# A change to a kernel

A Trainium2 kernel in Tile for eight cores. Each change is traced through the code before it is run; then its result is given, and at the end why.

## The inputs

From the reference program:

~~~python
D_MODEL = 1024
BATCH = 1
SEQ = 256
DEPTH = 2
MIX_WIDTH = D_MODEL
DA_WIDTH = MIX_WIDTH // 2
SC_WIDTH = MIX_WIDTH // 4
LRU_WIDTH = MIX_WIDTH - DA_WIDTH - SC_WIDTH
DA_HEAD_DIM = 64
DA_HEADS = DA_WIDTH // (2 * DA_HEAD_DIM)
Q_BLOCK = 128
NUM_BUCKETS = 32
MAX_DISTANCE = 128
SUBLN_EPS = 1e-5
SC_KERNEL = 3
LRU_BLOCKS = 4
LRU_BLOCK = LRU_WIDTH // LRU_BLOCKS
LRU_CONV = 4
LRU_C = 8.0
D_FF = 2816
RMS_EPS = 1e-6
NEG_INF = -1e30
IN_SPLIT_WIDTHS = (DA_WIDTH, DA_WIDTH, DA_WIDTH,
                   SC_WIDTH, SC_WIDTH, SC_WIDTH,
                   LRU_WIDTH, LRU_WIDTH)
IN_WIDTH = sum(IN_SPLIT_WIDTHS)
IN_SPLIT_POINTS = tuple(int(v) for v in np.cumsum(IN_SPLIT_WIDTHS)[:-1])
kernel_name = "hymba_diffattn_shortconv_rglru_macaron"
~~~

The reference program's inputs, by name, type and shape, before any split over the cores:

~~~text
x: bfloat16 [1, 256, 1024]
rel_bias: bfloat16 [32, 8]
ffn1_norm: bfloat16 [2, 1024]
ffn1_gate: bfloat16 [2, 1024, 2816]
ffn1_up: bfloat16 [2, 1024, 2816]
ffn1_down: bfloat16 [2, 2816, 1024]
mix_norm: bfloat16 [2, 1024]
w_in: bfloat16 [2, 1024, 2816]
w_out: bfloat16 [2, 1024, 1024]
lam_q1: bfloat16 [2, 64]
lam_k1: bfloat16 [2, 64]
lam_q2: bfloat16 [2, 64]
lam_k2: bfloat16 [2, 64]
subln_gain: bfloat16 [2, 128]
sc_conv_w: bfloat16 [2, 3, 256]
lru_conv_w: bfloat16 [2, 4, 256]
lru_conv_b: bfloat16 [2, 256]
lru_wa: bfloat16 [2, 4, 64, 64]
lru_ba: bfloat16 [2, 4, 64]
lru_wx: bfloat16 [2, 4, 64, 64]
lru_bx: bfloat16 [2, 4, 64]
lru_lambda: bfloat16 [2, 256]
ffn2_norm: bfloat16 [2, 1024]
ffn2_gate: bfloat16 [2, 1024, 2816]
ffn2_up: bfloat16 [2, 1024, 2816]
ffn2_down: bfloat16 [2, 2816, 1024]
final_norm: bfloat16 [1024]
~~~

## The kernel

This version passes the check below. Lines that stand in the diff are not repeated here, as marked.

~~~python
import math
import ml_dtypes
import numpy as np
import concourse.bass as bass
from concourse import mybir
D, S, DFF, NL = 1024, 256, 2816, 2
NC = 8
F = DFF // NC
FT = [(0, 128), (128, 128), (256, 96)]
KT = 8
C8 = ("core_a", "core_b", "hbm")
C4 = ("core_a", "core_b")
A = mybir.AluOpType
AF = mybir.ActivationFunctionType
BF = mybir.dt.bfloat16
F32 = mybir.dt.float32
I32 = mybir.dt.int32
AX = mybir.AxisListType
WM = 576
def input_shard_spec():
    s = {}
    for n in ("ffn1", "ffn2"):
        s[n + "_gate"] = (None, None, C8)
        s[n + "_up"] = (None, None, C8)
        s[n + "_down"] = (None, C8, None)
    s["w_out"] = (None, None, C8)
    s["rel_bias"] = (None, C4)
    s["lru_wa"] = (None, C4, None, "hbm")
    s["lru_wx"] = (None, C4, None, "hbm")
    s["lru_ba"] = (None, C4, "hbm")
    s["lru_bx"] = (None, C4, "hbm")
    s["lru_lambda"] = (None, C8)
    s["lru_conv_w"] = (None, None, C4)
    s["lru_conv_b"] = (None, C4)
    s["sc_conv_w"] = (None, None, C8)
    s["subln_gain"] = (None, "hbm")
    return s
def _bucket_onehot():
    n = np.maximum(np.arange(384) * -1 + 382 - 127, 0)
    nf = np.maximum(n, 1).astype(np.float32)
    large = 16 + (np.log(nf / np.float32(16)) / np.float32(math.log(8)) * np.float32(16)).astype(np.int32)
    large = np.minimum(large, 31)
    b = np.where(n < 16, n, large)
    u = 382 - np.arange(384)
    oh = np.zeros((33, 384), np.float32)
    for w in range(384):
        oh[32 if u[w] < 127 else b[w], w] = 1.0
    return oh.astype(ml_dtypes.bfloat16)
def kernel(tc, ins, outs):
    nc = tc.nc
    out = outs[0]
    V, SC, PE, GP, SP = nc.vector, nc.scalar, nc.tensor, nc.gpsimd, nc.sync
    eye = np.eye(128, dtype=np.float32)
    consts_np = np.concatenate([eye, eye[::-1], np.ones((128, 128), np.float32)], axis=1).astype(ml_dtypes.bfloat16)
    consts_d = nc.inline_tensor(consts_np, name="k_consts")
    oh_d = nc.inline_tensor(_bucket_onehot(), name="k_onehot")
    eyef_d = nc.inline_tensor(eye, name="k_eyef")
    tbl_d = nc.dram_tensor("k_bias_tbl", [2, 384], BF)
    pools = []
    def pool(name, **kw):
        p = (tc.psum_pool if kw.pop("psum", False) else tc.sbuf_pool)(name=name, **kw)
        pools.append(p)
        return p.__enter__()
    P = pool("persist", bufs=1)
    X = pool("xch", bufs=1)
    W = pool("wffn", bufs=3)
    T = pool("tmp", bufs=2)
    PG = pool("ps_gu", bufs=4, psum=True)
    PD = pool("ps_dn", bufs=2, psum=True)
    PM = pool("ps_ms", bufs=2, psum=True)
    def pt(shape, dt, name):
        return P.tile(shape, dt, name=name)
    spid = SP.partition_id()
# ... lines 74 to 79 stand in the diff
    LAST = ORDER[-1]
    a2a, agx, agy, ags = {}, {}, {}, {}
    for f, l in ORDER:
        for h in range(2):
            key = (f, l, h)
            if f == "mix":
                agy[key] = X.tile([128, NC, 128], BF, name=f"agy_{l}{h}")
            else:
                a2a[key] = X.tile([128, NC, 128], BF, name=f"a2a_{f}{l}{h}")
            agx[key] = X.tile([128, NC, 128], BF, name=f"agx_{f}{l}{h}")
            ags[key] = X.tile([128, NC, 1], F32, name=f"ags_{f}{l}{h}")
    allb = list(a2a.values()) + list(agx.values()) + list(agy.values()) + list(ags.values())
    ccm = tc.collective(replica_groups=[list(range(8))], shared_outs=[b[:] for b in allb], sems=len(allb))
    cc = ccm.__enter__()
    msm = tc.manual_schedule()
    msm.__enter__()
    semi = iter(cc.sems)
    def bcast(dst, src, **pat):
        s = next(semi)
        inc = cc.remote_dma_broadcast_einops(dst[:], src, remote_sem=s, **pat)
        cc.wait_inc(s, inc, acquire=[dst[:]])
    def gather(dst, src):
        bcast(dst, src, repeat="R p f -> S p R f")
    def alltoall(dst, src):
        bcast(dst, src, rearrange="R p S f -> S p R f")
    xr_ = ins["x"][0]
    xin = [pt([128, D], BF, f"xin{h}") for h in range(2)]
    consts = pt([128, 384], BF, "consts")
    ident, antid, ones = consts[:, 0:128], consts[:, 128:256], consts[:, 256:384]
# ... lines 109 to 146 stand in the diff
    relb = pt([33, 2], BF, "relb")
# ... lines 148 to 167 stand in the diff
    SP.dma_start(out=wax[:, :, 32:64], in_=ins["lru_wx"].rearrange("l o i j -> i (l o) j"))
    SP.dma_start(out=prow[0:8, :], in_=ins["lru_conv_w"].rearrange("l k c -> (l k) c"))
    SP.dma_start(out=prow[8:10, :], in_=ins["lru_conv_b"][:, :])
    SP.dma_start(out=prow[10:12, :], in_=ins["subln_gain"][:, :])
    SP.dma_start(out=prow[12:18, 0:32], in_=ins["sc_conv_w"].rearrange("l k c -> (l k) c"))
    SP.dma_start(out=prow[18:20, 0:32], in_=ins["lru_lambda"][:, :])
    SP.dma_start(out=prow[20:22, 0:32], in_=ins["lru_ba"].rearrange("l o c -> (l o) c"))
    SP.dma_start(out=prow[20:22, 32:64], in_=ins["lru_bx"].rearrange("l o c -> (l o) c"))
# ... lines 176 to 191 stand in the diff
    gown = {k: pt([128, 1], F32, f"gown_{k[0]}{k[1]}") for k in ORDER[1:]}
    xsg = {}
    def rms(s1, tag):
        r = T.tile([128, 1], F32, name="r", tag="r" + tag)
        GP.tensor_tensor(out=r[:], in0=s1[:], in1=neghalf[:], op=A.pow)
        return r
    def sum_stat(buf, c, tag):
        tot = T.tile([128, 1], F32, name="tot", tag="tot" + tag)
        V.tensor_reduce(out=tot[:], in_=buf[:].rearrange("p r o -> p (r o)"), axis=AX.X, op=A.add)
        s1 = T.tile([128, 1], F32, name="s1", tag="s1" + tag)
        V.tensor_scalar(out=s1[:], in0=tot[:], scalar1=c / D, scalar2=c * 1e-6, op0=A.mult, op1=A.add)
        return s1
# ... lines 204 to 218 stand in the diff
        i = ORDER.index(nxt)
        if i + 1 < len(ORDER):
            n2 = ORDER[i + 1]
            nx = T.tile([128, 128], F32, name="xsg", tag=f"xsg{h}")
            GP.tensor_scalar(out=nx[:], in0=xs, scalar1=gown[n2][:, 0:1], scalar2=None, op0=A.mult)
            xsg[h] = nx
    def ffn(f, l, h, x, s1f, state):
        key = (f, l, h)
        w, wd = wgu[f, l], wdn[f, l]
        last = (f, l) == LAST
        yield 0.0
        G = PG.tile([128, F], F32, name="G", tag="gu")
# ... lines 231 to 247 stand in the diff
            rT = PM.tile([128, 128], F32, name="rT", tag="ms")
# ... lines 249 to 275 stand in the diff
                PE.matmul(rd[:], ident, b[:, r, :], start=(r == 0), stop=(r == NC - 1))
# ... lines 277 to 283 stand in the diff
        V.tensor_tensor(out=xf[:], in0=rd[:], in1=rTs[:], op=A.add)
        xo = T.tile([128, 128], BF, name="xo", tag="xo")
        V.tensor_tensor(out=xo[:], in0=xf[:], in1=fnb[:], op=A.mult)
        gather(agx[key], xo[:])
        sqf = T.tile([128, 128], F32, name="sqf", tag="sqf")
        so = T.tile([128, 1], F32, name="so", tag="so")
        SC.activation(out=sqf[:], in_=xf[:], func=AF.Square, accum_out=so[:])
        gather(ags[key], so[:])
        yield 9.3
        s1 = sum_stat(ags[key], 1.0, "n")
        rf = rms(s1, "n")
        yield 9.6
        res = T.tile([128, D], BF, name="res", tag="res")
        bf_ = agx[key][:].rearrange("p r c -> p (r c)")
# ... lines 298 to 303 stand in the diff
    x0, s10 = [], []
    for h in range(2):
        sqx = T.tile([128, D], BF, name="sqx", tag="sqx")
        ss = T.tile([128, 1], F32, name="ss0", tag="ss0")
        SC.activation(out=sqx[:], in_=xin[h][:], func=AF.Square, accum_out=ss[:])
        s1 = pt([128, 1], F32, f"s10_{h}")
        V.tensor_scalar(out=s1[:], in0=ss[:], scalar1=4.0 / D, scalar2=4e-6, op0=A.mult, op1=A.add)
        s10.append(s1)
        xg = pt([128, KT, 128], BF, f"xg{h}")
        for j in range(2):
            tp = PG.tile([128, 4, 128], BF, name="tp", tag="gu")
            for k in range(4):
                PE.transpose(tp[:, k, :], xin[h][:, 128 * (4 * j + k):128 * (4 * j + k) + 128], ident)
            V.tensor_tensor(out=xg[:, 4 * j:4 * j + 4, :], in0=tp[:], in1=gcol[:, 4 * j:4 * j + 4].unsqueeze(2).to_broadcast([128, 4, 128]), op=A.mult)
        x0.append(xg)
    def prep0():
        yield 3.0
        gp2 = PM.tile([128, 48], BF, name="gp2", tag="ms")
        PE.transpose(gp2[:], gn[:], ident[0:48, 0:48])
        V.tensor_copy(out=gcol[:, 16:48], in_=gp2[:, 16:48])
        for k in ORDER[1:]:
            V.tensor_copy(out=gown[k][:], in_=gcol[:, bass.ds(vpid + GC[k], 1)])
        for h in range(2):
            op_ = PM.tile([128, 128], BF, name="op_", tag="ms")
            PE.transpose(op_[:], xown[:, h, :], ident)
            V.tensor_copy(out=xres[:, 128 * h:128 * h + 128], in_=op_[:])
            nx = T.tile([128, 128], F32, name="xsg", tag=f"xsg{h}")
            V.tensor_scalar(out=nx[:], in0=op_[:], scalar1=gown[ORDER[1]][:, 0:1], scalar2=None, op0=A.mult)
            xsg[h] = nx
    pc = pt([64, 40], F32, "pc")
    pcb = pt([64, 2], BF, "pcb")
    sp4 = pt([32, NL], F32, "sp4")
    nsp4 = pt([32, NL], F32, "nsp4")
    nl = pt([128, NL], F32, "nl")
    sg = pt([64, NL], F32, "sg")
    wg4, bgh, scd = [], [], []
    def prep1():
        yield 5.0
        pps = PM.tile([64, 40], BF, name="pps", tag="ms")
        PE.transpose(pps[:], prow[:], ident[0:40, 0:40])
        V.tensor_copy(out=pc[:], in_=pps[:])
        V.tensor_copy(out=pcb[:], in_=pps[:, 8:10])
        tps = PM.tile([2, 384], F32, name="tps", tag="ms")
# ... lines 347 to 355 stand in the diff
        u1 = pt([32, NL], F32, "u1")
        cr = pt([32, NL], F32, "cr")
        rec = pt([32, NL], F32, "rec")
        lnu = pt([32, NL], F32, "lnu")
        lmb = pc[0:32, 18:20]
        V.tensor_scalar(out=ab[:], in0=lmb, scalar1=-1.0, scalar2=None, op0=A.mult)
        V.tensor_tensor(out=ab[:], in0=ab[:], in1=lmb, op=A.max)
        SC.activation(out=ex[:], in_=ab[:], func=AF.Exp, scale=-1.0)
        V.tensor_scalar(out=u1[:], in0=ex[:], scalar1=1.0, scalar2=None, op0=A.add)
        V.tensor_scalar(out=cr[:], in0=u1[:], scalar1=-1.0, scalar2=None, op0=A.add)
        V.tensor_tensor(out=cr[:], in0=ex[:], in1=cr[:], op=A.subtract)
        V.reciprocal(out=rec[:], in_=u1[:])
        V.tensor_tensor(out=cr[:], in0=cr[:], in1=rec[:], op=A.mult)
        lp = pt([128, 2, NL, 64], F32, "lp")
        V.tensor_tensor(out=lp[:, 0], in0=lamt[:, 0], in1=lamt[:, 1], op=A.mult)
        V.tensor_tensor(out=lp[:, 1], in0=lamt[:, 2], in1=lamt[:, 3], op=A.mult)
        ls = pt([128, 2, NL], F32, "ls")
        V.tensor_reduce(out=ls[:], in_=lp[:], axis=AX.X, op=A.add)
        SC.activation(out=ls[:], in_=ls[:], func=AF.Exp)
        SC.activation(out=lnu[:], in_=u1[:], func=AF.Ln)
        V.tensor_tensor(out=nl[:], in0=ls[:, 1, :], in1=ls[:, 0, :], op=A.subtract)
        for l in range(NL):
            li = 0.8 - 0.6 * math.exp(-0.3 * l)
            V.tensor_scalar(out=nl[:, l:l + 1], in0=nl[:, l:l + 1], scalar1=-li, scalar2=None, op0=A.add)
            V.tensor_scalar(out=sg[:, l:l + 1], in0=pc[:, 10 + l:11 + l], scalar1=1.0 - li, scalar2=None, op0=A.mult)
        V.tensor_tensor(out=lnu[:], in0=lnu[:], in1=cr[:], op=A.add)
        V.tensor_scalar(out=ab[:], in0=lmb, scalar1=-1.0, scalar2=0.0, op0=A.mult, op1=A.max)
        V.tensor_tensor(out=lnu[:], in0=lnu[:], in1=ab[:], op=A.add)
        V.tensor_scalar(out=sp4[:], in0=lnu[:], scalar1=4.0, scalar2=None, op0=A.mult)
        V.tensor_scalar(out=nsp4[:], in0=lnu[:], scalar1=-4.0, scalar2=None, op0=A.mult)
        yield 6.0
        for l in range(NL):
            yield 6.0 + l
            w = pt([64, 4, 96], BF, f"wg4_{l}")
            wraw = pt([64, 96], BF, f"wraw_{l}")
            GP.tensor_copy(out=wraw[:, 0:64], in_=wax[:, l, :])
            V.tensor_copy(out=wraw[:, 64:96], in_=consts[0:64, bass.ds(vhf * 32, 32)])
            for k in range(4):
                V.tensor_scalar(out=w[:, k, :], in0=wraw[:], scalar1=pc[:, 4 * l + k:4 * l + k + 1], scalar2=None, op0=A.mult)
            wg4.append(w)
            bp = PM.tile([96, 1], F32, name="bp", tag="ms")
            PE.matmul(bp[:], wraw[:], pcb[:, l:l + 1], start=True, stop=True)
            b1 = pt([96, 1], F32, f"b1_{l}")
            V.tensor_scalar(out=b1[0:64], in0=bp[0:64], scalar1=pc[0:64, 20 + l:21 + l], scalar2=0.5, op0=A.add, op1=A.mult)
            V.tensor_copy(out=b1[64:96], in_=bp[64:96])
            bgh.append(b1)
            s = pt([32, 3, 32], BF, f"scd_{l}")
            for k in range(3):
                V.tensor_scalar(out=s[:, k, :], in0=consts[0:32, 0:32], scalar1=pc[0:32, 12 + 3 * l + k:13 + 3 * l + k], scalar2=None, op0=A.mult)
            scd.append(s)
    mst = []
    def mix_state(l):
        st = dict(za=[], v=[], lxs=pt([64, 3 + S], BF, f"lxs{l}"), hs=pt([32, S], F32, f"hs{l}"), cx=pt([32, 2 + S], BF, f"cx{l}"))
        GP.memset(st["lxs"][:, 0:3], 0.0)
        GP.memset(st["cx"][:, 0:2], 0.0)
        mst.append(st)
    def mixer(l, h, x, s1f, state):
        key = ("mix", l, h)
        w = wmx[l]
        o0 = 128 * h
        yield 0.0
        if h == 0:
            mix_state(l)
            V.tensor_scalar(out=w[:, :, 0:128], in0=w[:, :, 0:128], scalar1=0.125, scalar2=None, op0=A.mult)
        st = mst[l]
# ... lines 421 to 448 stand in the diff
        for m in range(2):
            PE.matmul(LL[m][:], antid, bm[:, m, 256 - nk:256], start=True, stop=False)
        for bk in range(nb):
# ... lines 452 to 566 stand in the diff
        for i, (f, l) in enumerate(ORDER):
            off = OFF[i] if h else 0.0
            gen = mixer(l, h, x, s1f, None) if f == "mix" else ffn(f, l, h, x, s1f, None)
            for dt in gen:
                yield t + off + dt
            t += DUR[f]
            key = (f, l, h)
            x = agx[key]
            if i + 1 < len(ORDER):
# ... lines 576 to 586 stand in the diff
        t = next(g, None)
        if t is not None:
            heap.append((t, i))
    while heap:
        heap.sort()
        t, i = heap.pop(0)
        t = next(gens[i], None)
        if t is not None:
            heap.append((t, i))
    msm.__exit__(None, None, None)
    ccm.__exit__(None, None, None)
    for p in reversed(pools):
        p.__exit__(None, None, None)
~~~

## The check

Each version is built for the chip and then run in the instruction-level simulator with its race detector on. The run must end, and the outputs must be finite and agree with the reference within bounds. A version can fail by a data race, a semaphore race, a deadlock, NaN or inf, wrong values, a read of memory that it has not written, or a refusal by the build. The simulator fills memory that was never written with NaN and refuses most reads of bytes that still belong to an earlier tile. Tile gives a tile its slot at its first write; tiles of one tag take their slots in the order in which the code first writes them, while other ready work may be reordered; a deadlock over slots is found when the kernel is built.

## Change 1, to the kernel above

~~~diff
--- before.py
+++ after.py
@@ -74,6 +74,8 @@
     sh = SP.snap(spid // 2)
     vpid = V.partition_id()
     vhf = V.snap(vpid % 2)
+    apid = SC.partition_id()
+    ahf = SC.snap(apid % 2)
     ORDER = []
     for l in range(NL):
         ORDER += [("ffn1", l), ("mix", l), ("ffn2", l)]
@@ -109,38 +111,62 @@
     gn = pt([48, 128], BF, "gn")
     GN = ("ffn1_norm", "mix_norm", "ffn2_norm")
     wgu, wdn, wmx, wo = {}, {}, {}, {}
-    def load_gu(f, l, split=False):
-        t = W.tile([128, KT, 2 * F], BF, name=f"wgu_{f}{l}", tag="wgu")
+    from concourse.mybir import DependencyClass, DependencyInfo, DependencyReason
+    loads = []
+    def queue(cost, fn):
+        loads.append((cost, fn))
+    def issue(budget, after=None):
+        first = True
+        while loads and budget > 0:
+            cost, fn = loads.pop(0)
+            ins_ = fn()
+            if first and after is not None:
+                tc.add_manual_dep(ins_.ins, after.ins.name, DependencyInfo(DependencyClass.Sync, DependencyReason.SCHED_ONLY), reason="load pacing")
+            first = False
+            budget -= cost
+    def qload(cost, out, in_):
+        queue(cost, lambda: SP.dma_start(out=out, in_=in_))
+    def load_gu(f, l):
+        def first():
+            t = W.tile([128, KT, 2 * F], BF, name=f"wgu_{f}{l}", tag="wgu")
+            wgu[f, l] = t
+            return t
         g = ins[f + "_gate"][l].rearrange("(k p) c -> p k c", p=128)
         u = ins[f + "_up"][l].rearrange("(k p) c -> p k c", p=128)
         for base, src in ((0, g), (F, u)):
             for k in range(0, KT, 2):
-                SP.dma_start(out=t[:, k:k + 2, base:base + F], in_=src[:, k:k + 2, :])
-        wgu[f, l] = t
+                def go(base=base, src=src, k=k):
+                    t = wgu[f, l] if (f, l) in wgu else first()
+                    return SP.dma_start(out=t[:, k:k + 2, base:base + F], in_=src[:, k:k + 2, :])
+                queue(0.54, go)
     def load_dn(f, l):
-        t = W.tile([128, 3, D], BF, name=f"wdn_{f}{l}", tag="wdn")
         d = ins[f + "_down"][l]
         for i, (o, n) in enumerate(FT):
-            SP.dma_start(out=t[0:n, i, :], in_=d[o:o + n, :])
-        wdn[f, l] = t
+            def go(i=i, o=o, n=n):
+                if (f, l) not in wdn:
+                    wdn[f, l] = W.tile([128, 3, D], BF, name=f"wdn_{f}{l}", tag="wdn")
+                return SP.dma_start(out=wdn[f, l][0:n, i, :], in_=d[o:o + n, :])
+            queue(0.75, go)
     def load_mx(l):
         t = pt([128, KT, WM], BF, f"wmx_{l}")
         w = ins["w_in"][l].rearrange("(k p) c -> p k c", p=128)
-        sl = lambda o, src, n: SP.dma_start(out=t[:, :, o:o + n], in_=w[:, :, src])
+        sl = lambda o, src, n, c: qload(c, t[:, :, o:o + n], w[:, :, src])
+        for o, base in ((0, 0), (128, 512)):
+            for j in range(2):
+                qload(0.73, t[:, 4 * j:4 * j + 4, o:o + 128], w[:, 4 * j:4 * j + 4, bass.ds(base + sh * 128, 128)])
+        sl(512, bass.ds(2304 + sh * 64, 64), 64, 0.73)
+        for j in range(3):
+            sl(256 + 32 * j, bass.ds(1536 + 256 * j + spid * 32, 32), 32, 0.45)
+        sl(256 + 96, bass.ds(2560 + spid * 32, 32), 32, 0.45)
         for j in range(2):
-            for o, base in ((0, 0), (128, 512), (384, 1024)):
-                SP.dma_start(out=t[:, 4 * j:4 * j + 4, o:o + 128], in_=w[:, 4 * j:4 * j + 4, bass.ds(base + sh * 128, 128)])
-        sl(512, bass.ds(2304 + sh * 64, 64), 64)
-        for j in range(3):
-            sl(256 + 32 * j, bass.ds(1536 + 256 * j + spid * 32, 32), 32)
-        sl(256 + 96, bass.ds(2560 + spid * 32, 32), 32)
+            qload(0.73, t[:, 4 * j:4 * j + 4, 384:512], w[:, 4 * j:4 * j + 4, bass.ds(1024 + sh * 128, 128)])
         wmx[l] = t
     def load_wo(l):
         t = pt([128, NC, 128], BF, f"wo_{l}")
         w = ins["w_out"][l]
-        SP.dma_start(out=t[0:64, :, :], in_=w[0:512, :].rearrange("(r p) c -> p r c", p=64))
-        SP.dma_start(out=t[64:96, :, :], in_=w[512:768, :].rearrange("(r p) c -> p r c", p=32))
-        SP.dma_start(out=t[96:128, :, :], in_=w[768:1024, :].rearrange("(r p) c -> p r c", p=32))
+        qload(0.73, t[0:64, :, :], w[0:512, :].rearrange("(r p) c -> p r c", p=64))
+        qload(0.36, t[64:96, :, :], w[512:768, :].rearrange("(r p) c -> p r c", p=32))
+        qload(0.36, t[96:128, :, :], w[768:1024, :].rearrange("(r p) c -> p r c", p=32))
         wo[l] = t
     neghalf = pt([128, 1], F32, "neghalf")
     V.memset(neghalf[:], -0.5)
@@ -148,20 +174,24 @@
     V.memset(relb[:], -1.0e30)
     prow = pt([40, 64], BF, "prow")
     V.memset(prow[:], 0.0)
+    warm = pt([128, 512], BF, "warm")
+    V.memset(warm[:], 1.0)
     SP.dma_start(out=xin[0][:], in_=xr_[0:128, :])
     SC.dma_start(out=consts[:], in_=consts_d[:, :])
     SC.dma_start(out=gn[0:16, :], in_=ins[GN[0]].rearrange("l (k p) -> (l k) p", p=128))
+    SP.dma_start(out=xin[1][:], in_=xr_[128:256, :])
     load_gu("ffn1", 0)
-    SP.dma_start(out=xin[1][:], in_=xr_[128:256, :])
+    load_dn("ffn1", 0)
+    issue(100)
     for i in (1, 2):
         SC.dma_start(out=gn[16 * i:16 * i + 16, :], in_=ins[GN[i]].rearrange("l (k p) -> (l k) p", p=128))
-    load_dn("ffn1", 0)
     xown = pt([128, 2, 128], BF, "xown")
     SP.dma_start(out=xown[:], in_=xr_.rearrange("(h p) d -> p h d", p=128)[:, :, bass.ds(spid * 128, 128)])
-    load_mx(0)
     oh = pt([33, 384], BF, "oh")
     wax = pt([64, NL, 64], BF, "wax")
     lamt = pt([128, 4, NL, 64], BF, "lamt")
+    load_mx(0)
+    issue(2.9)
     SP.dma_start(out=relb[0:32, :], in_=ins["rel_bias"][:, :])
     SP.dma_start(out=oh[:], in_=oh_d[:, :])
     SP.dma_start(out=wax[:, :, 0:32], in_=ins["lru_wa"].rearrange("l o i j -> i (l o) j"))
@@ -176,16 +206,17 @@
     for i, n in enumerate(("lam_q1", "lam_k1", "lam_q2", "lam_k2")):
         SP.dma_start(out=lamt[:, i, :, :], in_=ins[n].rearrange("(o l) d -> o l d", o=1).to_broadcast([128, NL, 64]))
     bm = pt([128, 2, 256], BF, "bm")
-    def load_rest():
-        load_wo(0)
-        load_gu("ffn2", 0)
-        load_dn("ffn2", 0)
-        load_gu("ffn1", 1)
-        load_dn("ffn1", 1)
-        load_mx(1)
-        load_wo(1)
+    issue(100)
+    load_wo(0)
+    load_gu("ffn2", 0)
+    load_dn("ffn2", 0)
+    load_gu("ffn1", 1)
+    load_dn("ffn1", 1)
+    load_mx(1)
+    load_wo(1)
     eyef = pt([128, 128], F32, "eyef")
     fnb = pt([128, 128], BF, "fnb")
+    BUDGET = 1.8
     gcol = pt([128, 48], F32, "gcol")
     GC = {("ffn1", 0): 0, ("ffn1", 1): 8, ("mix", 0): 16, ("mix", 1): 24, ("ffn2", 0): 32, ("ffn2", 1): 40}
     xres = pt([128, S], F32, "xres")
@@ -204,15 +235,16 @@
     def update(rd, h, key, nxt, g0):
         xs = xres[:, 128 * h:128 * h + 128]
         xo = T.tile([128, 128], BF, name="xo", tag="xo")
-        V.scalar_tensor_tensor(out=xo[:], in0=rd[:], scalar=gown[nxt][:, 0:1], in1=xsg[h][:], op0=A.mult, op1=A.add)
+        xi = V.scalar_tensor_tensor(out=xo[:], in0=rd[:], scalar=gown[nxt][:, 0:1], in1=xsg[h][:], op0=A.mult, op1=A.add)
         gather(agx[key], xo[:])
+        issue(BUDGET, xi)
         V.tensor_tensor(out=xs, in0=rd[:], in1=xs, op=A.add)
-        yield g0 + 0.3
+        yield g0 + 0.4
         sq = T.tile([128, 128], BF, name="sq", tag="sq")
         SC.activation(out=sq[:], in_=xs, func=AF.Square)
         st = PM.tile([128, 1], F32, name="st", tag="ms")
         PE.matmul(st[:], sq[:], ones[:, 0:1], start=True, stop=True)
-        yield g0 + 0.6
+        yield g0 + 0.65
         so = T.tile([128, 1], F32, name="so", tag="so")
         SC.copy(out=so[:], in_=st[:])
         gather(ags[key], so[:])
@@ -231,17 +263,17 @@
         U = PG.tile([128, F], F32, name="U", tag="gu")
         for k in range(KT):
             PE.matmul(G[:], x[:, k, :], w[:, k, 0:F], start=(k == 0), stop=(k == KT - 1))
-        yield 0.8
+        yield 0.7
         s1 = s1f()
         rh = rms(s1, "n")
         r2 = T.tile([128, 1], F32, name="r2", tag="r2")
         V.reciprocal(out=r2[:], in_=s1[:])
-        yield 1.3
+        yield 1.45
         for k in range(KT):
             PE.matmul(U[:], x[:, k, :], w[:, k, F:2 * F], start=(k == 0), stop=(k == KT - 1))
         th = T.tile([128, F], F32, name="th", tag="th")
         SC.activation(out=th[:], in_=G[:], func=AF.Tanh, scale=rh[:, 0:1])
-        yield 1.9
+        yield 2.2
         mm_ = T.tile([128, F], F32, name="mm_", tag="mm_")
         V.scalar_tensor_tensor(out=mm_[:], in0=th[:], scalar=1.0, in1=G[:], op0=A.add, op1=A.mult)
         if last:
@@ -249,27 +281,32 @@
             PE.transpose(rT[:], xres[:, 128 * h:128 * h + 128], eyef[:])
             rTs = pt([128, 128], F32, f"rTs{h}")
             SC.copy(out=rTs[:], in_=rT[:])
-        yield 2.5
+        yield 2.9
         hh = T.tile([128, F], BF, name="hh", tag="hh")
         hT = T.tile([128, 3, 128], BF, name="hT", tag="hT")
-        for i, (o, n) in enumerate(FT):
-            V.scalar_tensor_tensor(out=hh[:, o:o + n], in0=mm_[:, o:o + n], scalar=r2[:, 0:1], in1=U[:, o:o + n], op0=A.mult, op1=A.mult)
-        for i, (o, n) in enumerate(FT):
-            tp = PM.tile([128, 128], BF, name="hTp", tag="ms")
-            PE.transpose(tp[0:n, :], hh[:, o:o + n], ident)
-            SC.copy(out=hT[0:n, i, :], in_=tp[0:n, :])
+        tp = PM.tile([128, 3, 128], BF, name="hTp", tag="ms")
+        for a_, b_ in ((0, 128), (128, F)):
+            V.scalar_tensor_tensor(out=hh[:, a_:b_], in0=mm_[:, a_:b_], scalar=r2[:, 0:1], in1=U[:, a_:b_], op0=A.mult, op1=A.mult)
         yield 3.2
+        PE.transpose(tp[:, 0, :], hh[:, 0:128], ident)
+        SC.copy(out=hT[:, 0, :], in_=tp[:, 0, :])
+        PE.transpose(tp[:, 1, :], hh[:, 128:256], ident)
+        PE.transpose(tp[0:96, 2, :], hh[:, 256:F], ident)
+        SC.copy(out=hT[:, 1, :], in_=tp[:, 1, :])
+        SC.copy(out=hT[0:96, 2, :], in_=tp[0:96, 2, :])
+        yield 3.8
         Dp = [PD.tile([128, 512], F32, name="Dp", tag="dn") for _ in range(2)]
         for i, (o, n) in enumerate(FT):
             for j in range(2):
                 PE.matmul(Dp[j][:], hT[0:n, i, :], wd[0:n, i, 512 * j:512 * j + 512], start=(i == 0), stop=(i == 2))
-        yield 4.4
+        yield 5.2
         pay = T.tile([128, NC, 128], BF, name="pay", tag="pay")
         SC.copy(out=pay[:, 0:4, :], in_=Dp[0][:].rearrange("p (r c) -> p r c", r=4))
-        V.tensor_copy(out=pay[:, 4:8, :], in_=Dp[1][:].rearrange("p (r c) -> p r c", r=4))
+        pi = V.tensor_copy(out=pay[:, 4:8, :], in_=Dp[1][:].rearrange("p (r c) -> p r c", r=4))
         b = a2a[key]
         alltoall(b, pay[:])
-        yield 7.0
+        issue(BUDGET, pi)
+        yield 7.5
         rd = PM.tile([128, 128], F32, name="rd", tag="ms")
         for r in range(NC):
             if last:
@@ -277,7 +314,7 @@
             else:
                 PE.matmul(rd[:], b[:, r, :], ident, start=(r == 0), stop=(r == NC - 1))
         if not last:
-            yield from update(rd, h, key, ORDER[ORDER.index((f, l)) + 1], 7.5)
+            yield from update(rd, h, key, ORDER[ORDER.index((f, l)) + 1], 8.1)
             return
         yield 7.5
         xf = T.tile([128, 128], F32, name="xf", tag="xf")
@@ -298,6 +335,9 @@
         V.tensor_scalar(out=res[:, 0:640], in0=bf_[:, 0:640], scalar1=rf[:, 0:1], scalar2=None, op0=A.mult)
         SC.activation(out=res[:, 640:D], in_=bf_[:, 640:D], func=AF.Copy, scale=rf[:, 0:1])
         SP.dma_start(out=out[0, 128 * h:128 * h + 128, :], in_=res[:])
+    for i in range(8):
+        wp = PD.tile([128, 512], F32, name="wp", tag="dn")
+        PE.matmul(wp[:], warm[:, 0:128], warm[:], start=True, stop=True)
     gps = PM.tile([128, 48], BF, name="gps", tag="ms")
     PE.transpose(gps[:, 0:16], gn[0:16, :], ident[0:16, 0:16])
     V.tensor_copy(out=gcol[:, 0:16], in_=gps[:, 0:16])
@@ -347,9 +387,8 @@
         PE.matmul(tps[:], relb[:], oh[:], start=True, stop=True)
         tsb = pt([2, 384], BF, "tsb")
         SC.copy(out=tsb[:], in_=tps[:])
-        SP.dma_start(out=tbl_d[:, :], in_=tsb[:])
-        SP.dma_start(out=bm[:], in_=bass.AP(tbl_d, 0, [[1, 128], [384, 2], [1, 256]]))
-        load_rest()
+        SC.dma_start(out=tbl_d[:, :], in_=tsb[:])
+        SC.dma_start(out=bm[:], in_=bass.AP(tbl_d, 0, [[1, 128], [384, 2], [1, 256]]))
         yield 5.5
         ab = pt([32, NL], F32, "ab")
         ex = pt([32, NL], F32, "ex")
@@ -421,28 +460,35 @@
         Z = PG.tile([128, 3, 128], F32, name="Z", tag="gu")
         ZL = PM.tile([64, 128], F32, name="ZL", tag="ms")
         Vp = PD.tile([128, 128], F32, name="Vp", tag="dn")
-        for i in (0, 1, 2):
+        def zmm(i):
             for k in range(KT):
                 PE.matmul(Z[:, i, :], w[:, k, 128 * i:128 * i + 128], x[:, k, :], start=(k == 0), stop=(k == KT - 1))
-        yield 0.8
+        zmm(0)
+        zmm(1)
+        yield 0.7
         s1 = s1f()
         r = rms(s1, "n")
-        dg = T.tile([128, 128], BF, name="dg", tag="dg")
-        V.tensor_scalar(out=dg[:], in0=ident, scalar1=r[:, 0:1], scalar2=None, op0=A.mult)
-        yield 1.5
+        yield 1.05
         for k in range(KT):
             PE.matmul(ZL[:], w[:, k, 512:576], x[:, k, :], start=(k == 0), stop=(k == KT - 1))
-        yield 2.0
+        yield 1.6
+        dg = T.tile([128, 128], BF, name="dg", tag="dg")
+        SC.activation(out=dg[:], in_=ident, func=AF.Copy, scale=r[:, 0:1])
+        zmm(2)
+        yield 2.1
         rp = PG.tile([128, 128], F32, name="rp", tag="gu")
         PE.matmul(rp[:], ones, dg[:], start=True, stop=True)
         R = T.tile([128, 128], F32, name="R", tag="R")
         SC.copy(out=R[:], in_=rp[:])
         for k in range(KT):
             PE.matmul(Vp[:], x[:, k, :], w[:, k, 384:512], start=(k == 0), stop=(k == KT - 1))
-        yield 2.4
+        yield 2.45
         za = pt([128, 3, 128], BF, f"za_{l}{h}")
         V.tensor_tensor(out=za[:, 0:2, :], in0=Z[:, 0:2, :], in1=R[:].unsqueeze(1).to_broadcast([128, 2, 128]), op=A.mult)
         st["za"].append(za)
+        lxs = st["lxs"]
+        V.tensor_tensor(out=lxs[:, 3 + o0:3 + o0 + 128], in0=ZL[:], in1=R[0:64], op=A.mult)
+        yield 2.8
         nb = h + 1
         nk = 128 * nb
         LL = [PG.tile([128, nk], F32, name="L0", tag="gu"), PG.tile([128, nk], F32, name="L1", tag="gu")]
@@ -452,115 +498,108 @@
             for m in range(2):
                 PE.matmul(LL[m][:, 128 * bk:128 * bk + 128], za[64 * m:64 * m + 64, 0, :], st["za"][bk][64 * m:64 * m + 64, 1, :],
                           start=False, stop=(bk == nb - 1))
-        lxs = st["lxs"]
-        V.tensor_tensor(out=lxs[:, 3 + o0:3 + o0 + 128], in0=ZL[:], in1=R[0:64], op=A.mult)
         V.tensor_tensor(out=za[:, 2, :], in0=Z[:, 2, :], in1=R[:], op=A.mult)
+        g = PD.tile([96, 128], F32, name="g", tag="dn")
+        for k in range(4):
+            PE.matmul(g[:], wg4[l][:, k, :], lxs[:, k + o0:k + o0 + 128], start=(k == 0), stop=(k == 3))
         vt = pt([128, 128], BF, f"vt_{l}{h}")
         SC.activation(out=vt[:], in_=Vp[:], func=AF.Copy, scale=r[:, 0:1])
         st["v"].append(vt)
         pay = T.tile([128, 128], BF, name="payy", tag="payy")
-        yield 3.0
-        g = PD.tile([96, 128], F32, name="g", tag="dn")
-        for k in range(4):
-            PE.matmul(g[:], wg4[l][:, k, :], lxs[:, k + o0:k + o0 + 128], start=(k == 0), stop=(k == 3))
-        cx = st["cx"]
-        V.tensor_tensor(out=cx[:, 2 + o0:2 + o0 + 128], in0=za[32:64, 2, :], in1=za[64:96, 2, :], op=A.mult)
+        yield 3.2
         sm = lambda nm, dt=F32: T.tile([32, 128], dt, name=nm, tag=nm)
-        tr, ti, xr = sm("tr"), sm("ti"), sm("xrb")
-        SC.activation(out=tr[:], in_=g[0:32], func=AF.Tanh, scale=0.5, bias=bgh[l][0:32, 0:1])
         mx = T.tile([128, 2], F32, name="mx", tag="mx")
         pr = T.tile([128, 2, 256], F32, name="pr", tag="pr")
         sm2 = T.tile([128, 2], F32, name="sm2", tag="sm2")
         V.tensor_reduce(out=mx[:, 0:1], in_=LL[0][:], axis=AX.X, op=A.max, negate=True)
         V.tensor_reduce(out=mx[:, 1:2], in_=LL[1][:], axis=AX.X, op=A.max, negate=True)
+        tri = T.tile([64, 128], F32, name="tri", tag="tri")
+        xr = sm("xrb")
+        SC.activation(out=tri[:], in_=g[0:64], func=AF.Tanh, scale=0.5, bias=bgh[l][0:64, 0:1])
         SC.activation(out=pr[:, 0, 0:nk], in_=LL[0][:], func=AF.Exp, bias=mx[:, 0:1], accum_out=sm2[:, 0:1])
         SC.activation(out=pr[:, 1, 0:nk], in_=LL[1][:], func=AF.Exp, bias=mx[:, 1:2], accum_out=sm2[:, 1:2])
+        cx = st["cx"]
+        V.tensor_tensor(out=cx[:, 2 + o0:2 + o0 + 128], in0=za[32:64, 2, :], in1=za[64:96, 2, :], op=A.mult)
         th, a = sm("lth"), sm("a")
-        SC.activation(out=th[:], in_=tr[:], func=AF.Tanh, scale=sp4[:, l:l + 1], bias=sp4[:, l:l + 1])
-        SC.activation(out=ti[:], in_=g[32:64], func=AF.Tanh, scale=0.5, bias=bgh[l][32:64, 0:1])
-        SC.activation(out=xr[:], in_=g[64:96], func=AF.Identity, bias=bgh[l][64:96, 0:1])
-        SC.activation(out=a[:], in_=tr[:], func=AF.Exp, scale=nsp4[:, l:l + 1], bias=nsp4[:, l:l + 1])
+        SC.activation(out=th[:], in_=tri[0:32], func=AF.Tanh, scale=sp4[:, l:l + 1], bias=sp4[:, l:l + 1])
         gp = za[96:128, 2, :]
-        g2 = sm("g2")
-        lgb = sm("lgb")
-        SC.copy(out=lgb[:], in_=gp)
+        g2, lgb = sm("g2"), sm("lgb")
         SC.activation(out=g2[:], in_=gp, func=AF.Square)
-        GP.tensor_scalar(out=g2[:], in0=g2[:], scalar1=0.044715, scalar2=1.0, op0=A.mult, op1=A.add)
-        GP.tensor_tensor(out=g2[:], in0=g2[:], in1=lgb[:], op=A.mult)
-        yield 4.0
+        yield 3.9
         cp = PM.tile([32, 128], F32, name="cp", tag="ms")
         for k in range(3):
             PE.matmul(cp[:], scd[l][:, k, :], cx[:, k + o0:k + o0 + 128], start=(k == 0), stop=(k == 2))
+        SC.activation(out=xr[:], in_=g[64:96], func=AF.Identity, bias=bgh[l][64:96, 0:1])
+        SC.activation(out=a[:], in_=tri[0:32], func=AF.Exp, scale=nsp4[:, l:l + 1], bias=nsp4[:, l:l + 1])
+        wv = sm("wv")
+        V.scalar_tensor_tensor(out=wv[:], in0=th[:], scalar=1.0, in1=th[:], op0=A.add, op1=A.mult)
+        V.scalar_tensor_tensor(out=g2[:], in0=g2[:], scalar=1.0 / 0.044715, in1=gp, op0=A.add, op1=A.mult)
+        yield 4.4
         rs = T.tile([128, 1], F32, name="rs", tag="rs")
         rt = T.tile([128, 1], F32, name="rt", tag="rt")
         V.reciprocal(out=rs[:], in_=sm2[:, 1:2])
+        yi, y0 = sm("yi", I32), sm("y0", I32)
+        V.tensor_scalar(out=yi[:], in0=wv[:].bitcast(I32), scalar1=1, scalar2=None, op0=A.logical_shift_right)
         V.tensor_scalar(out=rt[:], in0=rs[:], scalar1=sm2[:, 0:1], scalar2=nl[:, l:l + 1], op0=A.mult, op1=A.mult)
+        V.tensor_scalar(out=y0[:], in0=yi[:], scalar1=-1.0, scalar2=float(0x5F3759DF), op0=A.mult, op1=A.add)
+        y = y0[:].bitcast(F32)
+        ysq = sm("ysq")
+        SC.activation(out=ysq[:], in_=y, func=AF.Square)
+        SC.activation(out=g2[:], in_=g2[:], func=AF.Tanh, scale=0.7978845608028654 * 0.044715)
         at = T.tile([128, 256], BF, name="at", tag="at")
         V.scalar_tensor_tensor(out=at[:, 0:nk], in0=pr[:, 1, 0:nk], scalar=rt[:, 0:1], in1=pr[:, 0, 0:nk], op0=A.mult, op1=A.add)
-        es = T.tile([128, 1], F32, name="es", tag="es")
-        V.tensor_scalar(out=es[:], in0=sm2[:, 0:1], scalar1=sm2[:, 0:1], scalar2=1e-5, op0=A.mult, op1=A.mult)
-        yield 4.6
+        yield 5.1
         tp = PM.tile([128, 2, 128], BF, name="atp", tag="ms")
         for bk in range(nb):
             PE.transpose(tp[:, bk, :], at[:, 128 * bk:128 * bk + 128], ident)
         ats = T.tile([128, 2, 128], BF, name="ats", tag="ats")
         SC.copy(out=ats[:, 0:nb, :], in_=tp[:, 0:nb, :])
-        wv = sm("wv")
-        V.scalar_tensor_tensor(out=wv[:], in0=th[:], scalar=1.0, in1=th[:], op0=A.add, op1=A.mult)
-        yi = sm("yi", I32)
-        V.tensor_scalar(out=yi[:], in0=wv[:].bitcast(I32), scalar1=1, scalar2=None, op0=A.logical_shift_right)
-        y0 = sm("y0", I32)
-        V.tensor_scalar(out=y0[:], in0=yi[:], scalar1=-1.0, scalar2=float(0x5F3759DF), op0=A.mult, op1=A.add)
-        gx = sm("gx")
-        GP.tensor_scalar(out=ti[:], in0=ti[:], scalar1=1.0, scalar2=math.sqrt(0.5), op0=A.add, op1=A.mult)
-        GP.tensor_tensor(out=gx[:], in0=ti[:], in1=xr[:], op=A.mult)
-        SC.activation(out=g2[:], in_=g2[:], func=AF.Tanh, scale=0.7978845608028654)
-        yield 5.0
+        es = T.tile([128, 1], F32, name="es", tag="es")
+        V.tensor_scalar(out=es[:], in0=sm2[:, 0:1], scalar1=sm2[:, 0:1], scalar2=1e-5, op0=A.mult, op1=A.mult)
+        wn, pn, yn = sm("wn"), sm("pn"), sm("yn")
+        V.tensor_tensor(out=wn[:], in0=ysq[:], in1=wv[:], op=A.mult)
+        V.scalar_tensor_tensor(out=pn[:], in0=wn[:], scalar=-10.0 / 3.0, in1=wn[:], op0=A.add, op1=A.mult)
+        yield 5.6
         o = PM.tile([128, 128], F32, name="o", tag="ms")
         for bk in range(nb):
             PE.matmul(o[:], ats[:, bk, :], st["v"][bk][:], start=(bk == 0), stop=(bk == nb - 1))
         os_ = T.tile([128, 128], F32, name="os_", tag="os_")
         ss = T.tile([128, 1], F32, name="ss", tag="ss")
         SC.activation(out=os_[:], in_=o[:], func=AF.Square, accum_out=ss[:])
-        y = y0[:].bitcast(F32)
+        V.scalar_tensor_tensor(out=yn[:], in0=pn[:], scalar=5.0, in1=y, op0=A.add, op1=A.mult)
         V.tensor_tensor(out=pay[64:96, :], in0=cp[:], in1=za[0:32, 2, :], op=A.mult)
-        def newton(it, y):
-            t1 = sm("nt1")
-            V.scalar_tensor_tensor(out=t1[:], in0=y, scalar=-0.5, in1=y, op0=A.mult, op1=A.mult)
-            V.tensor_tensor(out=t1[:], in0=t1[:], in1=wv[:], op=A.mult)
-            yn = sm(f"ny{it}")
-            V.scalar_tensor_tensor(out=yn[:], in0=t1[:], scalar=1.5, in1=y, op0=A.add, op1=A.mult)
-            return yn[:]
-        y = newton(0, y)
+        yield 6.0
         s1o = T.tile([128, 1], F32, name="s1o", tag="s1o")
         V.scalar_tensor_tensor(out=s1o[:], in0=ss[:], scalar=1.0 / 128, in1=es[:], op0=A.mult, op1=A.add)
         ro = rms(s1o, "o")
-        GP.tensor_scalar(out=g2[:], in0=g2[:], scalar1=1.0, scalar2=0.5, op0=A.add, op1=A.mult)
-        GP.tensor_tensor(out=g2[:], in0=g2[:], in1=lgb[:], op=A.mult)
-        y = newton(1, y)
-        yield 6.5
+        gx = sm("gx")
+        V.scalar_tensor_tensor(out=gx[:], in0=tri[32:64], scalar=1.0, in1=xr[:], op0=A.add, op1=A.mult)
+        pm, bb = sm("pm"), sm("bb")
+        V.scalar_tensor_tensor(out=pm[:], in0=th[:], scalar=math.sqrt(0.5) * 0.375, in1=yn[:], op0=A.mult, op1=A.mult)
+        V.tensor_tensor(out=bb[:], in0=pm[:], in1=gx[:], op=A.mult)
+        yield 6.7
         on = T.tile([128, 64], BF, name="on", tag="on")
-        V.tensor_scalar(out=on[:], in0=o[:, bass.ds(vhf * 64, 64)], scalar1=ro[:, 0:1], scalar2=None, op0=A.mult)
-        otp = PM.tile([64, 128], BF, name="otp", tag="ms")
-        PE.transpose(otp[:], on[:], ident)
-        SC.activation(out=pay[0:64, :], in_=otp[:], func=AF.Copy, scale=sg[:, l:l + 1])
-        pm = sm("pm")
-        V.tensor_tensor(out=pm[:], in0=th[:], in1=y, op=A.mult)
-        bb = sm("bb")
-        V.tensor_tensor(out=bb[:], in0=pm[:], in1=gx[:], op=A.mult)
+        SC.activation(out=on[:], in_=o[:, bass.ds(ahf * 64, 64)], func=AF.Copy, scale=ro[:, 0:1])
         hs = st["hs"]
         init = 0.0 if h == 0 else hs[:, 127:128]
         V.tensor_tensor_scan(out=hs[:, o0:o0 + 128], data0=a[:], data1=bb[:], initial=init, op0=A.mult, op1=A.add)
-        V.tensor_tensor(out=pay[96:128, :], in0=g2[:], in1=hs[:, o0:o0 + 128], op=A.mult)
+        g3 = sm("g3")
+        V.scalar_tensor_tensor(out=g3[:], in0=g2[:], scalar=1.0, in1=gp, op0=A.add, op1=A.mult)
+        V.scalar_tensor_tensor(out=pay[96:128, :], in0=g3[:], scalar=0.5, in1=hs[:, o0:o0 + 128], op0=A.mult, op1=A.mult)
+        yield 7.0
+        otp = PM.tile([64, 128], BF, name="otp", tag="ms")
+        PE.transpose(otp[:], on[:], ident)
+        oi = SC.activation(out=pay[0:64, :], in_=otp[:], func=AF.Copy, scale=sg[:, l:l + 1])
         gather(agy[key], pay[:])
-        yield 9.0
+        issue(BUDGET, oi)
+        yield 9.2
         Y = agy[key]
         rd = PM.tile([128, 128], F32, name="rdm", tag="ms")
         for k in range(NC):
             PE.matmul(rd[:], wo[l][:, k, :], Y[:, k, :], start=(k == 0), stop=(k == NC - 1))
-        yield from update(rd, h, key, ORDER[ORDER.index(("mix", l)) + 1], 9.5)
-    DUR = {"ffn1": 9.5, "ffn2": 9.5, "mix": 11.5}
-    OFF = [2.6, 4.0, 5.0, 5.0, 5.0, 5.0]
+        yield from update(rd, h, key, ORDER[ORDER.index(("mix", l)) + 1], 9.8)
+    DUR = {"ffn1": 10.8, "ffn2": 10.8, "mix": 11.6}
+    OFF = [0.75, 2.5, 4.5, 5.4, 5.4, 5.4]
     def stream(h):
         t = 0.0
         x, s1f = x0[h], (lambda: s10[h])
@@ -576,11 +615,11 @@
                 c = 1.0 if ORDER[i + 1][0] == "mix" else 4.0
                 s1f = lambda key=key, c=c: sum_stat(ags[key], c, "n")
     def late_loads():
-        yield 10.0
+        yield 30.0
         load_gu("ffn2", 1)
         load_dn("ffn2", 1)
-        SP.dma_start(out=eyef[:], in_=eyef_d[:, :])
-        SP.dma_start(out=fnb[:], in_=ins["final_norm"].rearrange("(o d) -> o d", o=1)[:, bass.ds(spid * 128, 128)].to_broadcast([128, 128]))
+        qload(0.2, eyef[:], eyef_d[:, :])
+        qload(0.2, fnb[:], ins["final_norm"].rearrange("(o d) -> o d", o=1)[:, bass.ds(spid * 128, 128)].to_broadcast([128, 128]))
     gens = [stream(0), stream(1), prep0(), prep1(), late_loads()]
     heap = []
     for i, g in enumerate(gens):
~~~

### Trace

1. Hunks in order.
- `apid`/`ahf`: SC registers.
- Load queue `loads`, `issue`, `qload`; `load_gu`/`load_dn` create W tiles when popped; `load_mx`, `load_wo` only queue.
- `warm` [128,512]; start-up order; `issue(2.9)`, `issue(100)`; the rest is queued, with no `load_rest`.
- `update`: `issue(BUDGET, xi)`, new times.
- `ffn`: one `hTp` bank for three transposes, new times, `issue(BUDGET, pi)`.
- Eight `wp` matmuls, tag dn.
- Bias table DMAs on SC.
- Mixer: `zmm`, `dg` on SC, `tri` [64,128], new GELU, new rsqrt, `on` on SC.
- `DUR`, `OFF`; late loads at 30.0.

2. Does each weight load come before its reader in the code? Start-up issues all of gu/dn ffn1 0 and mx 0. `issue(2.9)` pops four 0.73 items (2.9-2.19=0.71, then the fourth), and the next `issue(100)` pops the rest. The queue then holds wo0 (.73,.36,.36), eight .54, three .75, eight .54, three .75, mx1 (five .73, four .45, two .73), wo1. At 1.8 per call:
- call 1: wo0 and gu piece 1; call 2: gu 2-5; call 3: gu 6-8, dn 1; call 4: dn 2-3 and ffn1 1's gu 1.
- call 5: gu 2-5; 6: gu 6-8, dn 1; 7: dn 2-3, mx1 item 1; 8: mx1 items 2-4.
- call 9: mx1 items 5-8; 10: items 9-11; 11: wo1 and, queued by then, ffn2 1's gu 1.

3. Each stage before the last makes two calls per half. Calls 1-4 come in ffn1 0 (5.2, 5.95, 7.5, 8.25), ahead of ffn2 0 at 22.4. Call 7 is in mix 0, ahead of ffn1 1 at 33.2. Call 10 is in ffn2 0, ahead of mix 1 at 44.0, where `w[:, :, 0:128]` is scaled in place. The ffn2 1 loads, queued at 30.0, cost 6.97 with eyef and fnb and go out in about four calls, before 55.6. So no `wgu` KeyError arises, and no load lands after the scaling.

4. W has three slots. The fourth wgu tile, ffn2 1, is first written after time 30, when both halves of ffn1 0 have made their last reads of `w` and `wd` (3.8+0.75). That slot wait closes on older work.

5. Pacing edge: the first load of a call is tied to `xi`, `pi` or `oi`, which is already traced. If the load is the waiting side, SP waits only on earlier work, and none of those needs that load. The printed lines do not show the argument direction independently; `ins_` comes first, as the instruction being given the dependency.

6. PD, two slots, tag dn. Ffn `Dp` takes both at 3.8 and is read at 5.2. With `OFF[0] = 0.75`, half 1 reaches its `Dp` matmuls at 4.55, before half 0's reads. Can this deadlock? Half 1's first write needs `pay[:, 0:4, :]` or `pay[:, 4:8, :]` of half 0, and both come later in the code. In between sits prep1 at 5.0: PE `pps`, then V `pc`, then SC `tsb`. Were each engine held rigidly to code order, PE would stop at half 1's `Dp`, V would stop at `pc` and SC at `tsb`, and both `pay` copies would sit behind them: a cycle.

7. By the stated rule only the first writes within one tag keep code order, and other ready work may move. `pps` uses tag ms and needs nothing from `Dp`, so it can go ahead; half 0's reads need only half 0's `hT` and `wd`. The data graph has no edge from half 1's `Dp` to half 0's reads. Is a release later in the code tolerated at all? In the passing code at mix 1 (`OFF` 5.0), half 1's `cp` lives 9.0-10.0, half 0's `st` 9.8-10.1, and half 1's `o` is written at 10.0 before the `cp` read: three ms tiles on two slots. That shows later releases work, though it holds no cross-engine cycle like the one in step 6. What `tc.manual_schedule()` adds is not printed, so a remainder of doubt stays here.

8. PD elsewhere: mixer `Vp` 2.1-2.8, `g` 2.8-3.9, two at most; half 1 of mix 0 writes `Vp` at 4.6. The `wp` tiles have no reader and free after their matmul.

9. PG, four slots. Mix 0: half 0's `Z` to 2.8, half 1's `Z` from 2.5, plus `L0`, `L1` at 2.8: exactly four. `rp` is freed at 2.1. Ffn1 0: G and U of two halves, four. With slots drawn from a free pool, both fit.

10. PM, two slots. Mix 0: half 1's `ZL` 3.55-4.95 with half 0's `cp` 3.9-5.6; `atp` at 5.1 finds one free; half 1's `cp` from 6.4 with `o` to 6.7; `otp` at 7.0. Mix 1 at 5.4: half 1's `cp` from 9.3 with `st` 10.2-10.45; `atp` at 10.5. Never three.

11. PSUM flags. `zmm(2)` starts a group in Z's bank after groups 0 and 1 are complete, so clearing bits costs nothing; the Trainium skill's PSUM page says the clear leaves data. The three `hTp` transposes do not accumulate, and rows 96-127 of block 2 are never read. Tile orders PE writes against SC reads in that bank.

12. Arithmetic. w = wv·y²; `pn` = w²-10w/3; `yn` = (pn+5)y; with 0.375 that is y(15-10w+3w²)/8, the third-order step. A seed error near 3.4% leaves about 1e-4. For wv=0, `ysq` is near 1.7e38, finite, and w=0. `math.sqrt(0.5)` moved from `ti` into `pm`. GELU: (x²+1/0.044715)x times 0.044715 equals x+0.044715x³, and the 0.5 is in `pay[96:128]`. All factors are kept.

13. Operands. `tri` rows 32-63 use `bgh` rows 32-63, already halved in `b1[0:64]`. `gx` pairs `tri[32:64]` with `xr` at partition 0, and `g2` and `g3` pair partition 0 with 96. The Trainium skill's VectorE page warns of a hang and of NCC_IBIR297 for unequal start partitions; Tile adds the waits for the hang. For the refusal, the existing `cx` line already multiplies `za[32:64]` by `za[64:96]` through this same build, so the same form is accepted. `on` reads PSUM on SC, which is legal; `ahf` is SC's own register. `lgb` is never accessed.

14. First reads: `dg` follows `r`; `ysq` is written before `wn`; `sp4`, `nl`, `sg` come from prep1 near 5.5; `gcol[:, 16:48]` and `gown` from prep0 at 3.0, before 7.5. `bm` reads `tbl_d` after its write; both DMAs moved together, and issuing order is no completion order, so the tracked DRAM dependency must supply the wait, as it had to on SP.

15. Space: `warm` adds 1 KiB; the added small tiles roughly match those removed. The total is not added up here.

16. Weighing: no value fault, unwritten read or illegal operand was found. The riskiest access is half 1's `Dp` first write at 4.55 over half 0's tiles. It is closed by half 0's `pay` copies depending on nothing of half 1, provided that ready PE work may pass the blocked matmul. The forecast is a pass, with a slot deadlock as the main alternative.

Verdict before the run: it passes the check (chance of passing: 71 in 100).

### Result

The version deadlocked.

~~~text
concourse.bass_interp.DeadlockException: Deadlock detected!
Tile Dp_399 (needed by I-401, InstMatmult from kernel.py::301) is waiting for a slot of tag 'dn' of pool 'ps_dn' (bufs=2); all of that tag's slots are held by Dp_385, Dp_386.
If the tiles on a line above must be live at the same time, raise bufs= for their tag or give some of them another tag.
Core 0, ins I-402, InstMatmult from kernel.py::301 deadlocked waiting for instruction I-401, InstMatmult from kernel.py::301 to start in instruction I-402
Core 0, ins I-403, InstMatmult from kernel.py::301 deadlocked waiting for instruction I-402, InstMatmult from kernel.py::301 to start in instruction I-403
Core 0, ins I-406, InstMatmult from kernel.py::301 deadlocked waiting for instruction I-405, InstMatmult from kernels/tile_own_4
~~~

## Trying a fix

Step 6 found it; step 7 wrongly let `pps` pass. Dp_385 and Dp_386 are half 0's, Dp_399 half 1's; I-403 waiting for I-402, which writes the other `Dp` tile, shows PE in code order. The last line is cut. A repair must put half 0's `pay` copies before half 1's `Dp`: `OFF[0]` above 1.4.

~~~diff
--- before.py
+++ after.py
@@ -600,5 +600,5 @@
         yield from update(rd, h, key, ORDER[ORDER.index(("mix", l)) + 1], 9.8)
     DUR = {"ffn1": 10.8, "ffn2": 10.8, "mix": 11.6}
-    OFF = [0.75, 2.5, 4.5, 5.4, 5.4, 5.4]
+    OFF = [1.5, 2.5, 4.5, 5.4, 5.4, 5.4]
     def stream(h):
         t = 0.0
~~~

Half 1 now writes `Dp` at 5.3, after half 0's copies at 5.2; prep1 at 5.0 follows only matmuls that already own slots. Recounting gu, dn and ms in code order through all six stages gives at most four, two and two live tiles, and no memory is added. Half 1 finishes `ffn1` near 10.25, before its mixer at 13.3. A fault hidden behind the deadlock, such as a race or a refused operand, remains possible. Chance of passing: 77 in 100.

The patched version passed the check.

The run confirms that starting half 1 at 1.5 removes the deadlock and that the rest of the change passes; no chip ran the patched version. Of the cut from 2.6 to 0.75 it keeps 1.1 and gives up 0.75 of overlap. "A repair must put half 0's `pay` copies before half 1's `Dp`" is too strong: moving `prep1` behind the copies should open the ring too, though untested. The fault is cured.

## Why change 1 failed

Step 6's cycle stands, its `prep1` part likely, since the message does not show it. The deciding rule is that under `tc.manual_schedule()` each engine keeps issue order, so a matmul that waits for a slot holds everything behind it on PE. It comes from the message and `msm` in the code. Before the change, half 1's `Dp` came at 3.2 + 2.6 = 5.8, after half 0's copies at 4.4.

On a chip. The build stops while the instructions are being ordered, so no program exists and nothing reaches a chip.

The trace in hindsight. Step 7 went wrong: it dropped step 6's ring because "other ready work may move". That was assumed although `msm = tc.manual_schedule()` encloses the code and the generators are merged by hand on `yield` times, which points to issue order being kept.

Step 7's example shows that a later release can work, but it gives no support for the assumption. In the passing kernel's mix 1, `o` needs a third `ms` slot at 10.0, but the Vector product `V.tensor_tensor(out=pay[64:96, :], in0=cp[:], ...)` does not depend on `o` and frees `cp`. Strict engine order allows that too, so the case cannot tell the two rules apart.

Step 16 rests on the same assumption, stated as its proviso: half 0's copies depend on nothing of half 1 by data, but by engine order they do. The slot counts of steps 8 to 10 and the load order of steps 2 and 3 hold on recount, and the patched version's pass agrees with them.

To carry over. When a change moves the issue order under `tc.manual_schedule()`, as new `OFF` or `yield` times do, compare each tile's first write with the last use of the tile whose slot it needs. If the write is issued first, follow every engine's order between the two, other generators such as `prep1` included, for a ring.
